# Rescheduling of the chunk, slot-transpose and gathered-row work over the dense expert blocks

A Trainium2 kernel in raw Bass, reviewed for correctness before it was run.

## The reference

~~~python
import math
import jax, jax.numpy as jnp
from jax import lax
import numpy as np
D_MODEL = 1024
BATCH = 1
SEQ = 128
DEPTH = 2
DEC_BATCH = 1
DEC_SEQ = 512
PAST_LEN = 128
GRID_W = 64
HEAD_DIM = 64
N_Q_HEADS = 8
N_KV_HEADS = 2
Q_PER_KV = N_Q_HEADS // N_KV_HEADS
ATTN_WIDTH = N_Q_HEADS * HEAD_DIM
KV_WIDTH = N_KV_HEADS * HEAD_DIM
WINDOW = 128
BLOCK = 128
ROPE_BASE = 10000.0
ROT_AXIS = HEAD_DIM // 2
SG_GROUPS = 8
SG_CHUNK = 128
SG_WIDTH = D_MODEL - ATTN_WIDTH
SG_GROUP_DIM = SG_WIDTH // SG_GROUPS
IN_WIDTH = ATTN_WIDTH + 2 * KV_WIDTH + 2 * SG_WIDTH
SPLITS = (ATTN_WIDTH, ATTN_WIDTH + KV_WIDTH, ATTN_WIDTH + 2 * KV_WIDTH,
          ATTN_WIDTH + 2 * KV_WIDTH + SG_WIDTH)
PEER_HEADS = 8
PEER_KEYS = 128
PEER_EXPERTS = PEER_KEYS * PEER_KEYS
PEER_QDIM = 256
PEER_HALF = PEER_QDIM // 2
PEER_TOPK = 16
TOKEN_BLOCK = 128
LN_EPS = 1e-5
NEG_INF = -1e30
DEEPNORM_ALPHA = (2.0 * DEPTH) ** 0.25
DEEPNORM_BETA = (8.0 * DEPTH) ** -0.25
kernel_name = 'hymba_gmlp_swa_peer_deepnorm_step'
def layer_norm(x, g, b):
    xf = x.astype(jnp.float32)
    mu = jnp.mean(xf, axis=-1, keepdims=True)
    var = jnp.mean(jnp.square(xf - mu), axis=-1, keepdims=True)
    return ((xf - mu) * lax.rsqrt(var + LN_EPS) * g.astype(jnp.float32)
            + b.astype(jnp.float32)).astype(x.dtype)
def modulation(cond, w_mod, b_mod):
    m = jax.nn.silu(cond) @ w_mod + b_mod
    return jnp.split(m[..., None, :], 6, axis=-1)
def axial_rope(n_tokens):
    rows = n_tokens // GRID_W
    row = jnp.repeat(jnp.arange(rows), GRID_W).astype(jnp.float32)
    col = jnp.tile(jnp.arange(GRID_W), rows).astype(jnp.float32)
    inv_freq = 1.0 / (ROPE_BASE ** (jnp.arange(0, ROT_AXIS, 2, dtype=jnp.float32) / ROT_AXIS))
    ang_r = row[:, None] * inv_freq[None, :]
    ang_c = col[:, None] * inv_freq[None, :]
    return (jnp.cos(ang_r), jnp.sin(ang_r), jnp.cos(ang_c), jnp.sin(ang_c))
def _rotate(xh, cos, sin):
    x1, x2 = jnp.split(xh, 2, axis=-1)
    cos = cos[:, None, :]
    sin = sin[:, None, :]
    return jnp.concatenate([x1 * cos - x2 * sin, x1 * sin + x2 * cos], axis=-1)
def apply_axial_rope(x, rope):
    cr, sr, cc, sc = rope
    xf = x.astype(jnp.float32)
    out = jnp.concatenate([_rotate(xf[..., :ROT_AXIS], cr, sr),
                           _rotate(xf[..., ROT_AXIS:], cc, sc)], axis=-1)
    return out.astype(x.dtype)
def project_heads(h, w_in):
    B, T = h.shape[0], h.shape[1]
    p = h @ w_in
    q, k, v, su, sv = jnp.split(p, SPLITS, axis=-1)
    q = q.reshape(B, T, N_Q_HEADS, HEAD_DIM)
    k = k.reshape(B, T, N_KV_HEADS, HEAD_DIM)
    v = v.reshape(B, T, N_KV_HEADS, HEAD_DIM)
    return q, k, v, jax.nn.gelu(su), jax.nn.gelu(sv)
def sink_probs(logits, sink):
    s = jnp.broadcast_to(sink.astype(jnp.float32)[:, :, None, None], logits.shape[:-1] + (1,))
    p = jax.nn.softmax(jnp.concatenate([s, logits], axis=-1), axis=-1)
    return p[..., 1:]
def context_attention(q, k, v, sink):
    B, S = q.shape[0], q.shape[1]
    nb = S // BLOCK
    scale = HEAD_DIM ** -0.5
    qb = q.reshape(B, nb, BLOCK, N_KV_HEADS, Q_PER_KV, HEAD_DIM).transpose(1, 0, 2, 3, 4, 5)
    def one_block(qi):
        logits = jnp.einsum('bqkgd,bskd->bkgqs', qi, k).astype(jnp.float32) * scale
        p = sink_probs(logits, sink)
        return jnp.einsum('bkgqs,bskd->bqkgd', p.astype(v.dtype), v)
    o = lax.map(one_block, qb)
    return o.transpose(1, 0, 2, 3, 4, 5).reshape(B, S, ATTN_WIDTH)
def latent_attention(q, k, v, k_ctx, v_ctx, sink):
    B, T = q.shape[0], q.shape[1]
    nb = T // BLOCK
    scale = HEAD_DIM ** -0.5
    qb = q.reshape(B, nb, BLOCK, N_KV_HEADS, Q_PER_KV, HEAD_DIM)
    def band(x):
        xp = jnp.pad(x, ((0, 0), (BLOCK, BLOCK), (0, 0), (0, 0)))
        xp = xp.reshape(B, nb + 2, BLOCK, N_KV_HEADS, HEAD_DIM)
        return jnp.concatenate([xp[:, :-2], xp[:, 1:-1], xp[:, 2:]], axis=2)
    kb, vb = band(k), band(v)
    qpos = jnp.arange(nb)[:, None] * BLOCK + jnp.arange(BLOCK)[None, :]
    kpos = jnp.arange(nb)[:, None] * BLOCK - BLOCK + jnp.arange(3 * BLOCK)[None, :]
    mask = ((jnp.abs(qpos[:, :, None] - kpos[:, None, :]) <= WINDOW)
            & (kpos[:, None, :] >= 0) & (kpos[:, None, :] < T))
    lb = jnp.einsum('bnqkgd,bnjkd->bnkgqj', qb, kb).astype(jnp.float32) * scale
    lb = jnp.where(mask[None, :, None, None], lb, NEG_INF)
    lc = jnp.einsum('bnqkgd,blkd->bnkgql', qb, k_ctx).astype(jnp.float32) * scale
    p = sink_probs(jnp.concatenate([lb, lc], axis=-1), sink)
    pb = p[..., :3 * BLOCK].astype(v.dtype)
    pc = p[..., 3 * BLOCK:].astype(v.dtype)
    o = (jnp.einsum('bnkgqj,bnjkd->bnqkgd', pb, vb)
         + jnp.einsum('bnkgql,blkd->bnqkgd', pc, v_ctx))
    return o.reshape(B, T, ATTN_WIDTH)
def spatial_gating(u, v, ln_g, ln_b, w_s, b_s):
    B, T = u.shape[0], u.shape[1]
    v = layer_norm(v, ln_g, ln_b)
    vc = v.reshape(B, T // SG_CHUNK, SG_CHUNK, SG_GROUPS, SG_GROUP_DIM)
    s = jnp.einsum('gpq,bnqgc->bnpgc', w_s, vc) + b_s.T[:, :, None]
    return u * s.reshape(B, T, SG_WIDTH)
def peer(h, w_q, key1, key2, u_tab, v_tab):
    B, T, D = h.shape
    n = B * T
    x = h.reshape(n, D)
    q = (x @ w_q).reshape(n, PEER_HEADS, 2, PEER_HALF).astype(jnp.float32)
    s1 = jnp.einsum('nhd,kd->nhk', q[:, :, 0], key1.astype(jnp.float32))
    s2 = jnp.einsum('nhd,kd->nhk', q[:, :, 1], key2.astype(jnp.float32))
    t1, i1 = lax.top_k(s1, PEER_TOPK)
    t2, i2 = lax.top_k(s2, PEER_TOPK)
    cand = (t1[..., :, None] + t2[..., None, :]).reshape(n, PEER_HEADS, PEER_TOPK * PEER_TOPK)
    cand_idx = (i1[..., :, None] * PEER_KEYS + i2[..., None, :]).reshape(n, PEER_HEADS, PEER_TOPK * PEER_TOPK)
    top, pos = lax.top_k(cand, PEER_TOPK)
    idx = jnp.take_along_axis(cand_idx, pos, axis=-1)
    g = jax.nn.softmax(top, axis=-1)
    nblk = n // TOKEN_BLOCK
    def experts(args):
        xb, ib, gb = args
        a = jnp.einsum('thkd,td->thk', u_tab[ib], xb)
        w = (jax.nn.gelu(a.astype(jnp.float32)) * gb).astype(xb.dtype)
        return jnp.einsum('thk,thkd->td', w, v_tab[ib])
    out = lax.map(experts, (x.reshape(nblk, TOKEN_BLOCK, D),
                            idx.reshape(nblk, TOKEN_BLOCK, PEER_HEADS, PEER_TOPK),
                            g.reshape(nblk, TOKEN_BLOCK, PEER_HEADS, PEER_TOPK)))
    return out.reshape(B, T, D)
def post_norm_residual(x, y, gate, g, b):
    return layer_norm(DEEPNORM_ALPHA * x + gate * y, g, b)
def trunk_layer(x, mod, lw, rope, ctx_kv):
    (w_in, sg_ln_g, sg_ln_b, w_s, b_s, sink, w_o, ln1_g, ln1_b,
     peer_wq, peer_k1, peer_k2, peer_u, peer_v, ln2_g, ln2_b) = lw
    shift1, scale1, gate1, shift2, scale2, gate2 = mod
    h = x * (1.0 + scale1) + shift1
    q, k, v, su, sv = project_heads(h, w_in)
    sink = sink.reshape(N_KV_HEADS, Q_PER_KV)
    if ctx_kv is None:
        attn = context_attention(q, k, v, sink)
    else:
        q = apply_axial_rope(q, rope)
        k = apply_axial_rope(k, rope)
        attn = latent_attention(q, k, v, ctx_kv[0], ctx_kv[1], sink)
    sg = spatial_gating(su, sv, sg_ln_g, sg_ln_b, w_s, b_s)
    y = jnp.concatenate([attn, sg], axis=-1) @ w_o
    x = post_norm_residual(x, y, gate1, ln1_g, ln1_b)
    h = x * (1.0 + scale2) + shift2
    x = post_norm_residual(x, peer(h, peer_wq, peer_k1, peer_k2, peer_u, peer_v), gate2, ln2_g, ln2_b)
    return x, k, v
def setup_inputs(seed: int = 0) -> dict:
    key = jax.random.key(seed)
    ks = jax.random.split(key, 32)
    f32 = jnp.float32
    nrm = lambda k, shape, s: (jax.random.normal(k, shape, f32) * s)
    D = D_MODEL
    return {
        'x_prompt': nrm(ks[0], (BATCH, SEQ, D), 1.0),
        'x_sample': nrm(ks[1], (DEC_BATCH, DEC_SEQ, D), 1.0),
        'cache_k': nrm(ks[2], (DEC_BATCH, DEPTH, PAST_LEN, N_KV_HEADS, HEAD_DIM), 1.0),
        'cache_v': nrm(ks[3], (DEC_BATCH, DEPTH, PAST_LEN, N_KV_HEADS, HEAD_DIM), 1.0),
        'c': nrm(ks[4], (DEC_BATCH, D), 1.0),
        'c_ctx': nrm(ks[5], (D,), 1.0),
        'w_mod': nrm(ks[6], (DEPTH, D, 6 * D), D ** -0.5),
        'b_mod': nrm(ks[7], (DEPTH, 6 * D), 0.02),
        'w_in': nrm(ks[8], (DEPTH, D, IN_WIDTH), D ** -0.5),
        'sg_ln_g': 1.0 + nrm(ks[9], (DEPTH, SG_WIDTH), 0.02),
        'sg_ln_b': nrm(ks[10], (DEPTH, SG_WIDTH), 0.02),
        'w_s': nrm(ks[11], (DEPTH, SG_GROUPS, SG_CHUNK, SG_CHUNK), SG_CHUNK ** -0.5),
        'b_s': nrm(ks[12], (DEPTH, SG_GROUPS, SG_CHUNK), 0.02),
        'attn_sink': nrm(ks[13], (DEPTH, N_Q_HEADS), 0.1),
        'w_o': nrm(ks[14], (DEPTH, D, D), D ** -0.5 * DEEPNORM_BETA),
        'ln1_g': 1.0 + nrm(ks[15], (DEPTH, D), 0.02),
        'ln1_b': nrm(ks[16], (DEPTH, D), 0.02),
        'peer_wq': nrm(ks[17], (DEPTH, D, PEER_HEADS * PEER_QDIM), D ** -0.5),
        'peer_k1': nrm(ks[18], (DEPTH, PEER_KEYS, PEER_HALF), PEER_HALF ** -0.5),
        'peer_k2': nrm(ks[19], (DEPTH, PEER_KEYS, PEER_HALF), PEER_HALF ** -0.5),
        'peer_u': nrm(ks[20], (DEPTH, PEER_EXPERTS, D), D ** -0.5),
        'peer_v': nrm(ks[21], (DEPTH, PEER_EXPERTS, D), DEEPNORM_BETA),
        'ln2_g': 1.0 + nrm(ks[22], (DEPTH, D), 0.02),
        'ln2_b': nrm(ks[23], (DEPTH, D), 0.02),
    }
def reference(x_prompt, x_sample, cache_k, cache_v, c, c_ctx, w_mod, b_mod, w_in, sg_ln_g, sg_ln_b,
              w_s, b_s, attn_sink, w_o, ln1_g, ln1_b, peer_wq, peer_k1, peer_k2, peer_u, peer_v,
              ln2_g, ln2_b):
    rope = axial_rope(x_sample.shape[1])
    xp = x_prompt
    xs = x_sample
    new_k = []
    new_v = []
    for l in range(DEPTH):
        lw = (w_in[l], sg_ln_g[l], sg_ln_b[l], w_s[l], b_s[l], attn_sink[l], w_o[l], ln1_g[l], ln1_b[l],
              peer_wq[l], peer_k1[l], peer_k2[l], peer_u[l], peer_v[l], ln2_g[l], ln2_b[l])
        mod_ctx = modulation(c_ctx, w_mod[l], b_mod[l])
        mod_lat = modulation(c, w_mod[l], b_mod[l])
        xp, k_l, v_l = trunk_layer(xp, mod_ctx, lw, None, None)
        new_k.append(k_l)
        new_v.append(v_l)
        xs, _, _ = trunk_layer(xs, mod_lat, lw, rope, (cache_k[:, l], cache_v[:, l]))
    state_k = jnp.stack(new_k, axis=1)
    state_v = jnp.stack(new_v, axis=1)
    return (xp, xs, state_k, state_v)
_drawn_inputs = setup_inputs
def setup_inputs(seed=0):
    import zlib
    import numpy as np
    out = dict(_drawn_inputs(seed))
    spreads = {}
    factors = {'sg_ln_g': 4.285, 'sg_ln_b': 4.36, 'b_s': 4.445, 'attn_sink': 55.798}
    for name, (base, spread) in spreads.items():
        noise = np.random.default_rng([zlib.crc32(name.encode()), seed]).standard_normal(out[name].shape)
        drawn = base * np.exp(spread * noise) if base else spread * noise
        out[name] = __import__('jax').numpy.asarray(drawn.astype(out[name].dtype))
    for name, factor in factors.items():
        out[name] = (out[name] * factor).astype(out[name].dtype)
    return out
~~~

## The kernel before

This version passed the check below.

Parts that the change does not touch are left out, as marked.

~~~python
from contextlib import ExitStack
import concourse.bass as bass
from concourse import mybir
F32 = mybir.dt.float32
U32 = mybir.dt.uint32
ALU = mybir.AluOpType
ACT = mybir.ActivationFunctionType
AX = mybir.AxisListType
P = 128
D = 1024
DC = D // P
DEPTH = 2
TILES = 5
GROUPS = {"P": [0], "S": [1, 2, 3, 4]}
LATENT = TILES - 1
GATHERED = [0, 1, 2]
SEARCHED = [0, 1, 3, 4, 2]
U_DENSE = [3, 4]
V_DENSE = [3, 4, 1]
TOKENS = len(U_DENSE) * P
HEADS = 8
HD = 64
KV = 2
AW = HEADS * HD
SGG = 8
KEYS = 128
EXPERTS = KEYS * KEYS
TOPK = 16
PH = 8
SLOTS = PH * TOPK
ALPHA = (2.0 * DEPTH) ** 0.25
EPS = 1e-5
NEG = -8e30
LOWEST = -3.4e38
WR = 8
MR = 3
MODS = DEPTH * 3
MW = 4 * 512
M_COLS = 32
GP = 8
COLS = 512
IN_COLS = [(0, 512), (512, 256), (768, 512), (1280, 512)]
QUAD = 4
SUB = 16
SUBS = len(V_DENSE) * P // SUB
ACT_SUBS = TOKENS // SUB
CHUNKS = P // QUAD
LAST = 4
AHEAD = 3
BATCHES = KEYS // 2
ACT_BUFS = 4
ACTS_LATE = 5
OH_BUFS = 5
OH_AHEAD = OH_BUFS - 1
ACT_SIDE = QUAD - 1
PV_EARLY = 64
PV_LATE = 80
V_DONE = KEYS - 1
FRONT_USES = 80
def blocks(t):
    return [[0, 1, 4], [0, 1, 2, 4], [1, 2, 3, 4], [4, 2, 3]][t]
def runs(keyb):
    out = []
    for i, kb in enumerate(keyb):
        if out and out[-1][1] + out[-1][2] == kb and kb != 4:
            out[-1][2] += 1
        else:
            out.append([i, kb, 1])
    return out
def mask_cols(group, t):
    if group == "P":
        return 0, P
    return [(2 * P, 5 * P), (P, 5 * P), (P, 5 * P), (0, 3 * P)][t]
SLOT_BLOCKS = {51: 3, 80: 4, 106: 1}
CHUNK_BLOCKS = [(3, 53, 26), (4, 82, 23), (1, 108, 15)]
def u_order():
    order = []
    for b in range(KEYS):
        order.append(("u", b))
        if b in SLOT_BLOCKS:
            order.append(("slT", SLOT_BLOCKS[b]))
        for k, first, blocks in CHUNK_BLOCKS:
            order += [("g", k, q) for q in range(CHUNKS) if first + blocks * q // CHUNKS == b]
    return order
def gates_with(i):
    ends = [first + blocks * q // CHUNKS for _, first, blocks in CHUNK_BLOCKS
            for q in range(SUB // QUAD - 1, CHUNKS, SUB // QUAD)]
    return [part for part, b in enumerate(ends) if (b + 9) // 2 == i]
def stage_of(part):
    places = [part % 2 if part < 4 else (2, 0, 1)[(part - 4) % 3] for part in range(part + 1)]
    return places[part], places[:part].count(places[part])
def dense_tail():
    order = [(b, t) for b in range(KEYS - LAST) for t in range(len(V_DENSE))]
    return order + [(b, t) for t in range(len(V_DENSE)) for b in range(KEYS - LAST, KEYS)]
PLACED = [[stage_of(part)[0] for part in range(SUBS)].count(place) for place in range(3)]
ACC = ["P0", "P1", "P2", "P3", "O", "V"]
ROWS = [("u", 0, 0, SLOTS), ("v", 0, 0, PV_EARLY), ("u", 1, 0, SLOTS), ("v", 0, PV_EARLY, PV_LATE),
        ("v", 0, PV_LATE, SLOTS), ("u", 2, 0, SLOTS),
        ("v", 2, 0, SLOTS)]
FINISHED = [0, 2, 3, 4, 1]
MOD_BANKS = ["O", "O", "P3", "O", "O", "P3"]
LAYER_ROWS = sum(hi - lo for _, _, lo, hi in ROWS)
MOD_T = {0: ("begin", "V"), 3: ("turned", "V")}
def mod_layer(i):
    return i // 4
def mod_steps(point, l):
    if l == 0 and point == "begin":
        return range(0, 8)
    if l == 0 and point == "summed":
        return range(28, 30)
    if point in ("begin", "summed", "turned"):
        return range(0)
    kind, n = point
    if kind == "in":
        return range(32 * l + 2 * n + 8 * (1 - l), 32 * l + 2 * n + 8 * (1 - l) + 2)
    if kind == "head":
        return range(32 * l + 8 + n + 8 * (1 - l), 32 * l + 9 + n + 8 * (1 - l))
    if l == 0 and kind == "out":
        return range(24 + 2 * n, 26 + 2 * n)
    if l == 0 and kind == "query" and n < 2:
        return range(30 + n, 31 + n)
    return range(0)
MOD_ADDED = [{"begin": 0, "projected": 1, "attended": 2, "summed": 3}, {"projected": 4, "attended": 5}]
def plan_jobs(l):
# ... lines 125 to 174 left out
    for job in u_order():
        jobs.append((job, {"u": f"P{job[1] % 4}", "slT": "O", "g": f"T{job[-1] % 2}"}[job[0]]))
    jobs += [(("acc", t, half), ACC[2 * t + half]) for t in range(len(V_DENSE)) for half in range(2)]
    return jobs
BANK, NTH, TOTAL = {}, {}, {}
# ... lines 180 to 191 left out
def row_at(l, phase, k, row):
    nth = l * len(GATHERED + [0, 2]) * SLOTS
    for ph, tile, lo, hi in ROWS:
        if (ph, tile) == (phase, k) and lo <= row < hi:
# ... lines 196 to 199 left out
def build(nc, x_prompt, x_sample, cache_k, cache_v, cond, w_mod, b_mod, w_in, sg_ln_g, sg_ln_b,
          w_sT, b_sT, attn_sink, w_o, ln1_g, ln1_b, peer_wq, keysT, peer_u, peer_v, peer_uT, peer_vB, ln2_g, ln2_b, consts,
          y_prompt, y_sample, state_k, state_v):
    mod_rows = nc.dram_tensor("mod_rows", (DEPTH, 2, 4, D), F32, kind="Internal").ap()
    acts_d = nc.dram_tensor("acts_d", (DEPTH, KEYS // 4, P, 4 * TOKENS), F32, kind="Internal").ap()
    gate_d = nc.dram_tensor("gate_d", (DEPTH, KEYS // 8, P, SUBS, 8 * SUB), F32, kind="Internal").ap()
# ... lines 206 to 208 left out
    with ExitStack() as ctx:
        def sb(name, shape, dt=F32):
            return ctx.enter_context(nc.sbuf_tensor(name, shape, dt))
        def sem(name):
            return ctx.enter_context(nc.semaphore(name))
# ... lines 214 to 237 left out
        hots = [dense_h2[:, 0:D], dense_h2[:, D:2 * D]] + [row3[:, i, :] for i in range(3)]
        oh_a = [h[:, 0:512].rearrange("p (t n) -> p t n", t=QUAD) for h in hots]
        oh_b = [h[:, 512:1024].rearrange("p (t n) -> p t n", t=QUAD) for h in hots]
        act_in = dense_h2.rearrange("p (s b n) -> p s b n", s=2, b=4)
        gate_in = [area[:, 2048:5120].rearrange("p (s e t) -> p s e t", s=SUBS, t=SUB),
                   hT[:, 0:6, :].rearrange("p c n -> p (c n)").rearrange("p (s e t) -> p s e t", s=SUBS, t=SUB)]
        wexp_T = area[:, 5120:6144].rearrange("p (b n) -> p b n", b=4)
        qT = sb("qT", [P, 4, P])
# ... lines 246 to 274 left out
        part = left[:].bitcast(U32).rearrange("p (h j) -> p h j", h=PH)
        first = left[:].rearrange("p (h j) -> p h j", h=PH)
        hi = sb("hi", [P, PH, TOPK])
        lo = sb("lo", [P, PH, TOPK])
# ... lines 279 to 286 left out
        act_st = [a.rearrange("p (b n) -> p b n", b=2) for a in (
            late[:, 0:512], late[:, 512:1024], probs[:, 1, :], k_sb[:, 0:4, :].rearrange("p t n -> p (t n)"))]
        eidx = sb("eidx", [P, len(GATHERED), SLOTS], U32)
        gsm = sb("gsm", [P, 4, PH, TOPK])
        gsum = sb("gsum", [P, PH])
        dots = sb("dots", [P, len(GATHERED), SLOTS])
        def weights_of(k):
            return dots[:, k, :].rearrange("p (h j) -> p h j", h=PH)
# ... lines 295 to 308 left out
        bank = {b: ctx.enter_context(nc.psum_tensor(b, [P, 512], F32))
# ... lines 310 to 360 left out
        def _(sp):
# ... lines 362 to 364 left out
            for l in range(DEPTH):
# ... lines 366 to 379 left out
                slot = l * FRONT_USES
                ends = []
                wu = 0
                for gi, g in enumerate(GROUPS):
# ... lines 384 to 387 left out
                    for kind, n, w, c0, width in plan:
# ... lines 389 to 404 left out
                        for q in range(4):
                            if len(ends) >= WR:
                                sp.wait_ge(*ends[len(ends) - WR])
                            elif l and len(ends) == WR - 1:
                                sp.wait_ge(full[BANK["acc", 2, 1]], full_at(("acc", 2, 1), l - 1))
                            elif l:
                                sp.wait_ge(v_done, l * V_DONE - WR + len(ends) + 2)
                            sp.dma_start(w_ring[:, slot % WR, :, 0:width],
                                         chunks(w)[l, :, 2 * q:2 * q + 2, c0:c0 + width]
                                         ).then_inc(w_full[slot % WR], 16)
                            if q < 3:
                                wu += 1
                                ends.append((w_used, l * 60 + wu))
                            else:
                                job = (kind, g, 4 * n + 3) if kind == "query" else (kind, g, n, last)
                                ends.append((full[BANK[job]], full_at(job, l)))
                            slot += 1
                    if g == "P":
# ... lines 423 to 430 left out
                def store_gates(part):
                    n, q = divmod(part, SUBS // len(V_DENSE))
                    for last in (4 * q + 2, 4 * q + 3):
                        job = ("g", V_DENSE[n], last)
# ... lines 435 to 438 left out
                for i in range(KEYS // 2):
                    if i < WR // 2:
                        for end in ends[len(ends) - WR + 2 * i:len(ends) - WR + 2 * i + 2]:
                            sp.wait_ge(*end)
                    else:
                        b = 2 * i - WR + 1
# ... lines 445 to 554 left out
        def _(pe):
            pe.wait_ge(built, 6)
            taken_slots = [0]
            for l in range(DEPTH):
# ... lines 559 to 612 left out
                def project_out(g, t, ws):
                    last = t == len(GROUPS[g]) - 1
                    for n in range(2):
                        job = ("out", g, n, t)
                        out = begin(job)
                        for q in range(4):
# ... lines 619 to 623 left out
                            if q == 3:
                                finish(mm, job)
                            elif last:
                                mm.then_inc(w_used, 1)
                        modulation(("out", n))
# ... lines 629 to 643 left out
                def score(g, t, h):
# ... lines 645 to 649 left out
                    a = HD * (h // 4)
                    for i, kb, n in runs(blocks(t) if g == "S" else [0]):
                        mm = pe.matmul(out[:, i * P:(i + n) * P], qT_of[t % 2][a:a + HD, h % 4, :],
                                       kT[a:a + HD, kb:kb + n, :].rearrange("p t n -> p (t n)"), start=True, stop=True)
                    finish(mm, job)
                def weigh(g, t, kv):
                    keyb = blocks(t) if g == "S" else [0]
                    out = begin(("attn", g, t)) if kv == 0 else bank[BANK["attn", g, t]]
                    taken(("pT", g, t, 4 * kv + 2))
# ... lines 659 to 679 left out
                def attend(g):
                    nt = len(GROUPS[g])
                    heads = [(t, h) for t in range(nt) for h in range(HEADS)]
                    for n, (t, h) in enumerate(heads):
# ... lines 684 to 688 left out
                        pe.wait_ge(share_ready, l * (TILES * HEADS) + (GROUPS[g][t] * HEADS + h + 1))
                        for i in range(len(blocks(t)) if g == "S" else 1):
                            mm = pe.transpose(out[:, i * P:(i + 1) * P], exps[h % 4][:, i * P:(i + 1) * P], ident[:])
                        finish(mm, job)
# ... lines 693 to 703 left out
                for g, tiles in GROUPS.items():
                    nt = len(tiles)
                    modulation("begin")
                    if l:
                        pe.wait_ge(x_done, x_of(l - 1, 0) if g == "P" else x_at(l, 0))
                    elif g == "P":
                        pe.wait_ge(const_in, 16 * 2)
                    else:
# ... lines 712 to 771 left out
                for job in u_order():
                    out = begin(job)
                    k = job[1]
                    if job[0] == "u":
                        pe.wait_ge(block_full[k // 2 % (WR // 2)], 16 * (l * (KEYS * 2 // WR) + k // WR + 1))
                        w = uv_ring[:, k // 2 % (WR // 2), k % 2, :]
                        for c in range(DC):
                            mm = pe.matmul(out[:, 0:TOKENS], w[:, c * P:(c + 1) * P], hT[:, c, TOKENS:2 * TOKENS],
                                           start=c == 0, stop=c == DC - 1)
                    elif job[0] == "slT":
                        pe.wait_ge(slots_ready, l * len(V_DENSE) + V_DENSE.index(k) + 1)
                        for i, src in enumerate((kept[0], kept[1], weights_of(1)) if k == 1 else (r1[:], r2[:], gsm[:, 3])):
                            mm = pe.transpose(out[:, i * P:(i + 1) * P], src.rearrange("p h j -> p (h j)"), ident[:])
                    else:
                        n = V_DENSE.index(k) * CHUNKS + job[2]
                        pe.wait_ge(oh_ready, l * (len(V_DENSE) * CHUNKS) + n + 1)
                        if k in U_DENSE:
                            pe.wait_ge(oha_ready, l * (len(U_DENSE) * CHUNKS) + n + 1)
                        for j in range(QUAD):
                            mm = pe.matmul(out[:, j * P:(j + 1) * P], oh_b[n % OH_BUFS][:, j, :], oh_a[n % OH_BUFS][:, j, :],
                                           start=True, stop=True)
                    finish(mm, job)
                for t in range(len(V_DENSE)):
                    for half in range(2):
                        begin(("acc", t, half))
                for b, t in dense_tail():
# ... lines 798 to 803 left out
                    for half in range(2):
                        mm = pe.matmul(bank[ACC[2 * t + half]][:, :], w, uv_ring[:, b // 2 % (WR // 2), b % 2, half * 512:(half + 1) * 512],
                                       start=b == 0, stop=b == KEYS - 1)
                        if b == KEYS - 1:
                            finish(mm, ("acc", t, half))
                    if t == len(V_DENSE) - 1 and b < KEYS - 1:
                        mm.then_inc(v_done, 1)
        @block.scalar
        def _(act):
# ... lines 813 to 815 left out
            for l in range(DEPTH):
# ... lines 817 to 894 left out
                def gelu_dots(k):
                    b, uses = row_at(l, "u", k, SLOTS - 1)
                    act.wait_ge(row_used[b], uses + 2)
                    act.activation(dots[:, k, :], dots[:, k, :], ACT.Gelu_apprx_tanh).then_inc(gelu_done, 1)
# ... lines 899 to 934 left out
                        if j < 2 * PH:
                            job = ("query", g, j)
                            act.activation(qh[:, j % 2, 0:nt * P], ready(job)[:, 0:nt * P], ACT.Copy
                                           ).then_inc(emptied[BANK[job]], 1)
                        if j:
                            job = ("keys", g, j - 1)
                            src = ready(job)
                            if g == "S":
                                act.activation(scores[:, :, j - 1, :], src[:, P:4 * P].rearrange("p (t n) -> p t n", n=P),
                                               ACT.Copy)
                                if j > 8:
                                    act.wait_ge(key_used, l * (2 * PH) + (j - 8))
                            act.activation(key_ring[:, (j - 1) % 8, :] if g == "S" else prompt_keys[:, j - 1, :], src[:, 0:P],
                                           ACT.Copy).then_inc(emptied[BANK[job]], 1)
                            if j == 4:
                                modulation("turned")
                def scaled_hots(k, q):
                    n = V_DENSE.index(k) * CHUNKS + q
                    for j in range(ACT_SIDE):
                        t = q * QUAD + j
                        act.activation(oh_a[n % OH_BUFS][:, j, :], iota128, ACT.Abs, bias=slotT[:, 0, t:t + 1], scale=-1.0
                                       ).then_inc(oha_far, 1)
                    act.wait_ge(oha_far, (l * len(U_DENSE) * CHUNKS + n + 1) * ACT_SIDE)
                    for j in range(ACT_SIDE):
                        t = q * QUAD + j
                        ins = act.activation(oh_a[n % OH_BUFS][:, j, :], oh_a[n % OH_BUFS][:, j, :], ACT.Relu,
                                             scale=slotT[:, 3, t:t + 1], bias=slotT[:, 2, t:t + 1])
                    ins.then_inc(oha_ready, 1)
                for job in u_order():
                    if job[0] == "u":
                        b = job[1]
                        if b % 2 == 0 and b // 2 >= ACT_BUFS:
                            act.wait_ge(act_out[b // 2 % ACT_BUFS],
                                        16 * (l * (BATCHES // ACT_BUFS) + b // 2 // ACT_BUFS))
                        act.activation(act_st[b // 2 % ACT_BUFS][:, b % 2, :], ready(job)[:, 0:TOKENS], ACT.Gelu_apprx_tanh
                                       ).then_inc(emptied[BANK[job]], 1)
                        if b == 20:
                            top_softmax(1)
                        if b == 45:
                            top_softmax(3)
                        if b == 68:
                            top_softmax(4)
                        if b == 104:
                            gelu_dots(1)
                    elif job[0] == "slT":
                        k = job[1]
                        out = ready(job)
                        if k in U_DENSE:
                            act.activation(slotT[:, 3, :], out[:, 2 * P:3 * P], ACT.Copy, scale=-1.0)
                            act.activation(slotT[:, 0:3, :].rearrange("p a n -> p (a n)"), out[:, 0:3 * P], ACT.Copy
                                           ).then_inc(emptied[BANK[job]], 1)
                            act.wait_ge(emptied[BANK[job]], emptied_at(job, l))
                            for q in range(OH_AHEAD):
                                scaled_hots(k, q)
                        else:
                            act.activation(slotT[:, 0:3, :].rearrange("p a n -> p (a n)"), out[:, 0:3 * P], ACT.Copy
                                           ).then_inc(emptied[BANK[job]], 1)
                    else:
                        _, k, q = job
                        s, col = divmod(V_DENSE.index(k) * CHUNKS + q, SUB // QUAD)
                        place, before = stage_of(s)
                        if col == 0 and before:
                            act.wait_ge(gate_out[place], 32 * (l * PLACED[place] + before))
                        st = gate_st[place].rearrange("p c (e t) -> p c e t", t=SUB)[:, :, :, col * QUAD:(col + 1) * QUAD]
                        act.activation(st, ready(job)[:, :].rearrange("p (t c e) -> p c e t", t=QUAD, c=DC), ACT.Copy
                                       ).then_inc(emptied[BANK[job]], 1)
                        if k in U_DENSE and q + OH_AHEAD < CHUNKS:
                            scaled_hots(k, q + OH_AHEAD)
                        if col == SUB // QUAD - 1:
                            act.wait_ge(emptied[BANK["g", k, q - 1]], emptied_at(("g", k, q - 1), l))
                            act.wait_ge(emptied[BANK[job]], emptied_at(job, l))
                            act.dma_start(gate_d[l].rearrange("(c h) p s n -> h s p c n", h=2)[0, s],
                                          gate_st[place][:, :, 0:P]).then_inc(gate_out[place], 16)
                for b in range(KEYS):
                    act.wait_ge(gate_ld[b // 8 % 2], 16 * (l * (KEYS // 16) + b // 16 + 1))
                    if b >= 4:
                        act.wait_ge(v_done, l * V_DONE + b - 3)
                    act.activation(wdot_T[:, b % 4, :].rearrange("p (s t) -> p s t", t=SUB),
                                   gate_in[b // 8 % 2][:, ACT_SUBS:SUBS, b % 8, :], ACT.Copy).then_inc(wdot_ready, 1)
                    if b == 24:
                        top_softmax(2)
                    if b == 80:
                        gelu_dots(2)
        @block.vector
        def _(dve):
            for b in bank:
                dve.sem_inc(emptied[b], 1)
            for s in row_used:
                dve.sem_inc(s, 1)
            dve.sem_inc(x_done, 1)
            dve.memset(m_bias, 0.0).then_inc(bias_clear, 1)
            dve.wait_ge(const_in, 16 * 2)
            for l in range(DEPTH):
                chain = [0]
                def link(ins):
                    chain[0] += 1
                    ins.then_inc(vchain, 1)
                    dve.wait_ge(vchain, chain[0])
                def note(ins):
                    chain[0] += 1
                    ins.then_inc(vchain, 1)
                def ready(job):
                    dve.wait_ge(full[BANK[job]], full_at(job, l))
                    return bank[BANK[job]]
                def empty(ins, job):
                    ins.then_inc(emptied[BANK[job]], 1)
                    dve.wait_ge(emptied[BANK[job]], emptied_at(job, l))
                def modulation(point):
                    i = MOD_ADDED[l].get(point)
                    if g != "P" or i is None:
                        return
                    dve.wait_ge(m_bias_in[i % 2], 16 * 4 * (i // 2 + 1))
                    if i - 2 in MOD_T:
                        dve.wait_ge(full[BANK["modT", i - 2]], full_at(("modT", i - 2), 0))
                    elif i >= 2:
                        dve.wait_ge(mod_stored[(i - 2) // 3][(i - 2) % 3 - 1], 16 * 4)
                    out = ready(("mod", i))
                    for half in range(2):
                        rows = slice(64 * half, 64 * half + 64)
                        scale = (4 * i % 12 + 2 * half) // 2 in (1, 4)
                        ins = dve.scalar_tensor_tensor(m_sum[rows, i % 2, :], out[rows, :], 1.0 if scale else 0.0,
                                                       m_bias[rows, i % 2, :], ALU.add, ALU.add)
                    empty(ins, ("mod", i))
                def layer_norm_stats(src, width):
# ... lines 1059 to 1076 left out
                def finish_tile(k, total, layer):
# ... lines 1078 to 1080 left out
                    dve.wait_ge(x_done, x_of(layer, k))
                def finish_gathered(k):
                    b, uses = row_at(l, "v", k, SLOTS - 1)
                    dve.wait_ge(row_used[b], uses + 2)
                    dve.wait_ge(row3_in, 48 * (l + 1))
# ... lines 1086 to 1088 left out
                    finish_tile(k, acc[k], l)
                def dot_rows(k, lo, hi):
                    for row in range(lo, hi):
                        b, uses = row_at(l, "u", k, row)
# ... lines 1093 to 1096 left out
                def prompt_rows(n):
                    dot_rows(0, prompt_row[0], prompt_row[0] + n)
                    prompt_row[0] += n
                def add_rows(k, lo, hi):
                    for row in range(lo, hi):
                        b, uses = row_at(l, "v", k, row)
# ... lines 1103 to 1149 left out
                def split_positions():
# ... lines 1151 to 1155 left out
                    link(dve.scalar_tensor_tensor(hi[:], pos[:], -48.0, hi[:], ALU.add, ALU.max))
                    note(dve.tensor_scalar(first, hi[:], 8.0, 8.0, ALU.mult, ALU.add))
                    link(dve.tensor_scalar(lo[:], hi[:], 4.0, 24.0, ALU.mult, ALU.add))
                    link(dve.scalar_tensor_tensor(first, hi[:], 16.0, first, ALU.mult, ALU.min))
                    link(dve.tensor_tensor(first, first, lo[:], ALU.min))
                    link(dve.scalar_tensor_tensor(first, hi[:], 48.0, first, ALU.add, ALU.min))
                    link(dve.tensor_tensor(lo[:], pos[:], first, ALU.subtract))
                def pick(k, half, which):
                    src = (hi, lo)[which]
# ... lines 1165 to 1178 left out
                def expert_numbers(k):
                    a, b = kept if k == 1 else (r1[:], r2[:])
                    number = tmp[:, 0:SLOTS].rearrange("p (h j) -> p h j", h=PH)
                    link(dve.scalar_tensor_tensor(number, a, 128.0, b, ALU.mult, ALU.add))
                    dve.tensor_scalar(eidx[:, k, :].rearrange("p (h j) -> p h j", h=PH), number,
                                      float(l * EXPERTS), None, ALU.add).then_inc(idx_ready, 1)
                    dve.wait_ge(idx_ready, l * len(GATHERED) + k + 1)
                def choose(k, step):
                    if step == 0:
                        best_pairs(0)
                    elif step == 1:
                        best_pairs(1)
                        softmax_in(k)
                    elif step == 2:
                        split_positions()
                        pick(k, 0, 0)
                    elif step == 3:
                        pick(k, 0, 1)
                        pick(k, 1, 0)
                    elif step == 4:
                        pick(k, 1, 1)
                    elif k in GATHERED:
                        expert_numbers(k)
                def choosing(k, i):
                    if i < 2 * PH:
                        half_keys(i, scores[:, k - 2, i, :], None)
                    elif i < 2 * PH + 6:
                        choose(k, i - 2 * PH)
                def slots_out(k):
# ... lines 1208 to 1211 left out
                    dve.sem_inc(slots_ready, 1)
                def one_hots(k, q):
                    n = V_DENSE.index(k) * CHUNKS + q
                    if q == 0:
                        dve.wait_ge(emptied["O"], emptied_at(("slT", k), l))
                    if n >= OH_BUFS:
                        pk, pq = divmod(n - OH_BUFS, CHUNKS)
                        old = ("g", V_DENSE[pk], pq)
                        dve.wait_ge(full[BANK[old]], full_at(old, l))
                    ts = slice(q * QUAD, (q + 1) * QUAD)
                    ins = dve.tensor_tensor(oh_b[n % OH_BUFS], slotT[:, 1, ts].unsqueeze(2).to_broadcast([P, QUAD, KEYS]),
                                            iota128.unsqueeze(1).to_broadcast([P, QUAD, KEYS]), ALU.is_equal)
                    for j in range(ACT_SIDE if k in U_DENSE else 0, QUAD):
                        t = q * QUAD + j
                        ins = dve.tensor_scalar(oh_a[n % OH_BUFS][:, j, :], iota128, slotT[:, 0, t:t + 1],
                                                slotT[:, 2, t:t + 1], ALU.is_equal, ALU.mult)
                    ins.then_inc(oh_ready, 1)
                def weights_T(b):
                    dve.wait_ge(act_ld[b // 4 % 2], 16 * (l * (KEYS // 8) + b // 8 + 1))
                    dve.wait_ge(gate_ld[b // 8 % 2], 16 * (l * (KEYS // 16) + b // 16 + 1))
                    if b >= 4:
                        dve.wait_ge(v_done, l * V_DONE + b - 3)
                    dve.tensor_tensor(wexp_T[:, b % 4, :].rearrange("p (s t) -> p s t", t=SUB),
                                      act_in[:, b // 4 % 2, b % 4, :].rearrange("p (s t) -> p s t", t=SUB),
                                      gate_in[b // 8 % 2][:, 0:ACT_SUBS, b % 8, :], ALU.mult).then_inc(w_ready, 1)
                def gated_sum(t):
# ... lines 1238 to 1241 left out
                def close_tile(t, layer):
                    finish_tile(V_DENSE[t], h2[:, 2 + t, :], layer)
                def rotate(src, dst, t, nh, perm):
                    n = nh * HD
# ... lines 1246 to 1266 left out
                def take_qk(g, n, t):
                    job = ("in", g, n, t)
                    out = ready(job)
                    if n == 0 and g == "S":
                        empty(rotate(out[:, :], q_sb[:, t, :], t, HEADS, True), job)
                    elif n == 0:
                        empty(dve.tensor_copy(q_sb[:, t, :].rearrange("p (b a d) -> p a b d", a=2, d=HD),
                                              out[:, :].rearrange("p (a b d) -> p a b d", a=2, d=HD)), job)
# ... lines 1275 to 1358 left out
                for gi, (g, tiles) in enumerate(GROUPS.items()):
# ... lines 1360 to 1365 left out
                    if l and not latent:
                        for t in range(1, len(V_DENSE)):
                            close_tile(t, l - 1)
                    if latent:
                        prompt_rows(28)
                    modulation("projected")
                    dve.wait_ge(layer_in, (l + 1) * (16 * 8))
                    attend(g)
                    modulation("attended")
                    if latent:
                        prompt_rows(GP)
                    dve.wait_ge(rows_in, (2 * l + (gi + 1)) * 48)
                    for t in range(nt):
                        for n in range(2):
                            residual(g, n, t)
                        norm_modulate(g, t)
                    if latent:
                        prompt_rows(SLOTS - 28 - 40 - GP)
                    modulation("summed")
                    for j in range(2 * PH):
                        if latent and j == 8:
                            expert_weights(0)
                        if latent and j >= 8:
                            add_rows(0, 8 * (j - 8), 8 * (j - 7))
                        first_tile_keys(g, j)
                    for step in range(6):
                        choose(tiles[0], step)
                for i in range(2 * PH + 6):
                    dot_rows(1, 16 * i // 22, 16 * (i + 1) // 22)
                    choosing(3, i)
                slots_out(3)
                for i in range(2 * PH + 6):
                    dot_rows(1, 16 + 16 * i // 22, 16 + 16 * (i + 1) // 22)
                    one_hots(3, i)
                    choosing(4, i)
                slots_out(4)
                for i in range(10):
                    one_hots(3, 22 + i)
                    dot_rows(1, 32 + i, 33 + i)
                dot_rows(1, 42, 50)
                for i in range(CHUNKS):
                    one_hots(4, i)
                    dot_rows(1, 50 + 78 * i // CHUNKS, 50 + 78 * (i + 1) // CHUNKS)
                slots_out(1)
                for i in range(CHUNKS):
                    one_hots(1, i)
                    add_rows(0, PV_EARLY + i // 2, PV_EARLY + (i + 1) // 2)
                for b in range(KEYS):
                    weights_T(b)
                    if b < 32:
                        add_rows(0, PV_LATE + 3 * b // 2, PV_LATE + 3 * (b + 1) // 2)
                        choosing(2, b)
                    elif b < 80:
                        if b == 32:
                            finish_gathered(0)
                        dot_rows(2, (b - 32) * 8 // 3, (b - 31) * 8 // 3)
                    else:
                        if b == 80:
                            expert_weights(2)
                        add_rows(2, (b - 80) * 8 // 3, (b - 79) * 8 // 3)
                finish_gathered(2)
                for t in range(len(V_DENSE)):
                    gated_sum(t)
                    if l == DEPTH - 1 or t == 0:
                        close_tile(t, l)
                dve.sem_clear(vchain)
_OUTS = [((1, 128, 1024), 'float32'), ((1, 512, 1024), 'float32'),
         ((1, 2, 128, 2, 64), 'float32'), ((1, 2, 128, 2, 64), 'float32')]
def _constants():
    import numpy as np
    grid_w, axis = 64, HD // 2
    pos = np.arange(512)
    inv = (1.0 / (np.float32(10000.0) ** (np.arange(0, axis, 2, dtype=np.float32) / np.float32(axis)))).astype(np.float32)
    cos, sin = [], []
    for where in (pos // grid_w, pos % grid_w):
        ang = where.astype(np.float32)[:, None] * inv[None, :]
        cos += [np.cos(ang), np.cos(ang)]
        sin += [-np.sin(ang), np.sin(ang)]
    both = np.stack([np.concatenate(cos, 1), np.concatenate(sin, 1)]).astype(np.float32)
    both = both.reshape(2, 4, P, HD).transpose(2, 0, 1, 3).reshape(P, -1)
    return np.concatenate([both, np.tile(np.arange(KEYS, dtype=np.float32), (P, 1))], 1)
def kernel(**inputs):
    import numpy as np
    import concourse.bacc as bacc
    from concourse.bass_utils import run_bass_kernel_spmd as run
    a = {name: np.asarray(v) for name, v in inputs.items()}
    laid = {
        "x_prompt": a["x_prompt"], "x_sample": a["x_sample"], "cache_k": a["cache_k"], "cache_v": a["cache_v"],
        "cond": np.concatenate([np.stack([a["c_ctx"], a["c"][0]]).reshape(2, DC, P).transpose(2, 1, 0),
                                np.zeros((P, DC, M_COLS - 2), np.float32)], 2),
        "w_mod": a["w_mod"],
        "b_mod": a["b_mod"],
        "w_in": a["w_in"], "sg_ln_g": a["sg_ln_g"], "sg_ln_b": a["sg_ln_b"],
        "w_sT": a["w_s"].transpose(0, 3, 1, 2), "b_sT": a["b_s"].transpose(0, 2, 1),
        "attn_sink": a["attn_sink"],
        "w_o": np.concatenate([a["w_o"][:, 0:AW].reshape(DEPTH, KV, HEADS // KV, HD, D).transpose(0, 2, 1, 3, 4)
                               .reshape(DEPTH, AW, D), a["w_o"][:, AW:]], 1), "ln1_g": a["ln1_g"], "ln1_b": a["ln1_b"],
# ... lines 1463 to 1473 left out
    for name, v in laid.items():
        v = np.ascontiguousarray(v)
        arrays[f"in_{name}_dram"] = v
        args.append(nc.dram_tensor(f"in_{name}_dram", v.shape, mybir.dt.from_np(v.dtype), kind="ExternalInput").ap())
    for i, (shape, dtype) in enumerate(_OUTS):
        args.append(nc.dram_tensor(f"out_{i}_dram", shape, mybir.dt.from_np(np.dtype(dtype)),
# ... lines 1480 to 1484 left out
~~~

## The change

The change retimes the PEER phase so that Vector, Scalar and Tensor work line up better. Tile 3's one-hot chunks are spread at one per block while tile 4 is being searched, and the remaining ten are packed two per block afterwards. The slot transposes, softmaxes and GELU of the dots move to matching blocks. Nine search steps of tile 2 move ahead of the dense value loop, and the gathered rows of tiles 0 and 2 are divided anew over blocks 0 to 18, 19 to 70 and 71 to 122, so that the last tile closes before the loop ends.

~~~diff
--- before.py
+++ after.py
@@ -55,9 +55,15 @@
 ACT_SIDE = QUAD - 1
 PV_EARLY = 64
 PV_LATE = 80
 V_DONE = KEYS - 1
+SEARCHED_EARLY = 9
+LAST_U = 19
+LAST_V = 71
+LAST_END = 123
 FRONT_USES = 80
+def part_of(rows, b, first, end):
+    return rows * (b - first) // (end - first)
 def blocks(t):
     return [[0, 1, 4], [0, 1, 2, 4], [1, 2, 3, 4], [4, 2, 3]][t]
 def runs(keyb):
     out = []
@@ -70,22 +76,26 @@
 def mask_cols(group, t):
     if group == "P":
         return 0, P
     return [(2 * P, 5 * P), (P, 5 * P), (P, 5 * P), (0, 3 * P)][t]
-SLOT_BLOCKS = {51: 3, 80: 4, 106: 1}
-CHUNK_BLOCKS = [(3, 53, 26), (4, 82, 23), (1, 108, 15)]
+SLOT_BLOCKS = {56: 3, 81: 4, 108: 1}
+SEARCH_CHUNKS = 22
+def chunk_block(k, q):
+    if k == 3:
+        return 58 + q if q < SEARCH_CHUNKS else 81 + (q - SEARCH_CHUNKS) // 2
+    first, blocks = {4: (87, 21), 1: (110, 15)}[k]
+    return first + blocks * q // CHUNKS
 def u_order():
     order = []
     for b in range(KEYS):
         order.append(("u", b))
         if b in SLOT_BLOCKS:
             order.append(("slT", SLOT_BLOCKS[b]))
-        for k, first, blocks in CHUNK_BLOCKS:
-            order += [("g", k, q) for q in range(CHUNKS) if first + blocks * q // CHUNKS == b]
+        for k in V_DENSE:
+            order += [("g", k, q) for q in range(CHUNKS) if chunk_block(k, q) == b]
     return order
 def gates_with(i):
-    ends = [first + blocks * q // CHUNKS for _, first, blocks in CHUNK_BLOCKS
-            for q in range(SUB // QUAD - 1, CHUNKS, SUB // QUAD)]
+    ends = [chunk_block(k, q) for k in V_DENSE for q in range(SUB // QUAD - 1, CHUNKS, SUB // QUAD)]
     return [part for part, b in enumerate(ends) if (b + 9) // 2 == i]
 def stage_of(part):
     places = [part % 2 if part < 4 else (2, 0, 1)[(part - 4) % 3] for part in range(part + 1)]
     return places[part], places[:part].count(places[part])
@@ -967,15 +977,15 @@
                             act.wait_ge(act_out[b // 2 % ACT_BUFS],
                                         16 * (l * (BATCHES // ACT_BUFS) + b // 2 // ACT_BUFS))
                         act.activation(act_st[b // 2 % ACT_BUFS][:, b % 2, :], ready(job)[:, 0:TOKENS], ACT.Gelu_apprx_tanh
                                        ).then_inc(emptied[BANK[job]], 1)
-                        if b == 20:
+                        if b == 30:
                             top_softmax(1)
-                        if b == 45:
+                        if b == 51:
                             top_softmax(3)
-                        if b == 68:
+                        if b == 75:
                             top_softmax(4)
-                        if b == 104:
+                        if b == 107:
                             gelu_dots(1)
                     elif job[0] == "slT":
                         k = job[1]
                         out = ready(job)
@@ -1010,11 +1020,11 @@
                     if b >= 4:
                         act.wait_ge(v_done, l * V_DONE + b - 3)
                     act.activation(wdot_T[:, b % 4, :].rearrange("p (s t) -> p s t", t=SUB),
                                    gate_in[b // 8 % 2][:, ACT_SUBS:SUBS, b % 8, :], ACT.Copy).then_inc(wdot_ready, 1)
-                    if b == 24:
+                    if b == 17 - SEARCHED_EARLY + 2:
                         top_softmax(2)
-                    if b == 80:
+                    if b == LAST_V:
                         gelu_dots(2)
         @block.vector
         def _(dve):
             for b in bank:
@@ -1398,10 +1408,10 @@
                     dot_rows(1, 16 + 16 * i // 22, 16 + 16 * (i + 1) // 22)
                     one_hots(3, i)
                     choosing(4, i)
                 slots_out(4)
-                for i in range(10):
-                    one_hots(3, 22 + i)
+                for i in range(CHUNKS - SEARCH_CHUNKS):
+                    one_hots(3, SEARCH_CHUNKS + i)
                     dot_rows(1, 32 + i, 33 + i)
                 dot_rows(1, 42, 50)
                 for i in range(CHUNKS):
                     one_hots(4, i)
@@ -1409,22 +1419,26 @@
                 slots_out(1)
                 for i in range(CHUNKS):
                     one_hots(1, i)
                     add_rows(0, PV_EARLY + i // 2, PV_EARLY + (i + 1) // 2)
+                for i in range(SEARCHED_EARLY):
+                    choosing(2, i)
                 for b in range(KEYS):
                     weights_T(b)
-                    if b < 32:
-                        add_rows(0, PV_LATE + 3 * b // 2, PV_LATE + 3 * (b + 1) // 2)
-                        choosing(2, b)
-                    elif b < 80:
-                        if b == 32:
+                    if b < LAST_U:
+                        add_rows(0, PV_LATE + part_of(SLOTS - PV_LATE, b, 0, LAST_U),
+                                 PV_LATE + part_of(SLOTS - PV_LATE, b + 1, 0, LAST_U))
+                        choosing(2, SEARCHED_EARLY + b)
+                    elif b < LAST_V:
+                        if b == LAST_U:
                             finish_gathered(0)
-                        dot_rows(2, (b - 32) * 8 // 3, (b - 31) * 8 // 3)
-                    else:
-                        if b == 80:
+                        dot_rows(2, part_of(SLOTS, b, LAST_U, LAST_V), part_of(SLOTS, b + 1, LAST_U, LAST_V))
+                    elif b < LAST_END:
+                        if b == LAST_V:
                             expert_weights(2)
-                        add_rows(2, (b - 80) * 8 // 3, (b - 79) * 8 // 3)
-                finish_gathered(2)
+                        add_rows(2, part_of(SLOTS, b, LAST_V, LAST_END), part_of(SLOTS, b + 1, LAST_V, LAST_END))
+                    elif b == LAST_END:
+                        finish_gathered(2)
                 for t in range(len(V_DENSE)):
                     gated_sum(t)
                     if l == DEPTH - 1 or t == 0:
                         close_tile(t, l)
~~~

## The check

The check is the build for the chip, then a run in the instruction-level simulator with its race detector on. The run must end, and the outputs must be finite and agree with the reference within bounds. The ways it can end:

A. it passes
B. a data race: two accesses to the same memory (SBUF, PSUM or DRAM) that nothing orders, a PSUM bank conflict among them
C. a semaphore race: a wait that different increments can meet, or an increment or clear that is not ordered with a wait and can change what the wait sees
D. deadlock or hang: instructions wait on each other for ever, whether the build finds the cycle, the simulator stops, or the run times out
E. NaN or inf turns up in an output or on the way
F. wrong values: finite, but they differ from the reference by more than the check allows
G. a read of memory that was never written or still holds another tile's data, or an access out of bounds
H. the build refuses the kernel: no space, an operand or instruction that the hardware rules do not allow, or a check of the builder such as low-precision accumulation
I. the chip stops the program with an error

## The review, before the run

**Row split in the value loop.** `part_of` telescopes: 48 rows over b 0..18, 128 over 19..70 and 128 over 71..122. Each range begins at zero and ends at the full count, and the order still follows `ROWS`. `finish_gathered(2)` runs once, at b = 123. Safe.

**Search of tile 2.** `choosing(2, 0..8)` runs before the loop and `choosing(2, 9 + b)` inside it. Steps 9..21 fall at b = 0..12 and later calls do nothing. `expert_numbers(2)` therefore precedes the first `dot_rows(2, ...)` at b = 19. The early steps read `scores[:, 0]`, and tiles 3 and 4 already ran the same helpers during the u phase.

**ACT against DVE in the value loop.** `top_softmax(2)` sits at b = 10 and its input comes at DVE b = 8. DVE at b = 8 needs `v_done` of 5, which ACT's first ten products allow. `gelu_dots(2)` at ACT b = 71 needs the rows that end at DVE b = 70. No cycle.

**Earlier softmax and GELU positions.** `top_softmax(4)` at block 75 needs `choosing(4, 17)`. That follows `one_hots(3, 17)`, which waits for chunk 12 at block 70. `gelu_dots(1)` at 107 needs `one_hots(4, 31)`, which waits for chunk 26 at block 104. Both close.

**Gate stores.** The last part ends at block 124, so `gates_with` now reaches i = 66 where it reached 65 before. The SP code that consumes values past 63 is left out, so this is a smaller open point.

**Place of least trust: `SLOT_BLOCKS` 81 against `chunk_block(3, q)`.** Chunks 0..21 of tile 3 sit at blocks 58..79, and chunks 22..31 at 81..85. `u_order` appends `("slT", 4)` right after `("u", 81)` and before the chunks of that block. The order is therefore slT 4, then g(3,22) to g(3,31). Before the change tile 3's last chunk was at block 78 and slT 4 at 80, so every chunk of tile 3 was past when the transpose came.

`slotT` is a single buffer. At slT 4 ACT writes `slotT[:, 3, :]` and `slotT[:, 0:3, :]`. DVE issues `slots_out(4)` and only then `one_hots(3, SEARCH_CHUNKS + i)`, which reads `slotT[:, 1, ts]` and columns of `slotT[:, 0]` and `slotT[:, 2]`.

ACT's copy is ordered after PE's transposes, and those only after `slots_ready`, which precedes DVE's reads for chunks 22 and up. No semaphore runs from those reads to ACT's write, or from the write to the reads for chunks 22 to 28. The old path was oh_ready, then PE g(3,31), then `full`, then ACT; it no longer exists. The Trainium skill's "Trainium Architecture — The Big Picture" says engines are ordered only by semaphores. Whichever side goes first, the pair is unordered.

The one-hot ring breaks too. `scaled_hots(4, 0)` has n = 32 and writes `oh_a[32 % 5]`, which is slot 2. That slot holds chunk 22, scaled but not yet known to be consumed. `scaled_hots` has no wait of its own against PE and relied on `ready(("g", k, q))` of the earlier chunks.

ACT then blocks itself. By slT 4 it has run `scaled_hots(3, 0..25)`, giving 26 × 3 = 78 increments of `oha_far`. `scaled_hots(4, 0)` adds 3, making 81, and waits for (32 + 1) × 3 = 99. The missing increments belong to `scaled_hots(3, 26..31)`, later in ACT's own stream. PE then stalls at g(3,24) for bank T0, which only ACT empties, and DVE stalls at `one_hots(3, 29)`.

So this version cannot pass. The open question is which report comes first. The unordered `slotT` accesses and the `oh_a[2]` overwrite happen while engines still move. The hang shows only when everything has stopped, so a detector that checks each access reports the race first.

Chances: A 2%, B 57%, C 2%, D 35%, E 1%, F 2%, G 1%, H 0%, I 0%.

Forecast: B.

## The result

The version failed with a data race.

~~~text
RaceCondition: Single-core race (core 0)
WRITE(qT) without proper synchronization with prior op READ(qT) which is Activation instruction #573, but this WRITE is only synchronized with Activation instructions through #572.
Prior Instruction I-17409 : ACT Activation wait:S[oha_far]>=78 out=[dt.float32@h2_set+3072:[[5120, 128], [1, 128]]] in=[dt.float32@h2_set+3072:[[5120, 128], [1, 128]], dt.float32@qT_set+356:[[512, 128], [1, 1]], dt.float32@qT_set+484:[[512, 128], [1, 1]], 0] func=ActivationFunctionType.Relu 
Current Instruction I-17418 : ACT Activation wait:S[full_O]>=12 out=[dt.float32@qT_set+384:[[512, 128], [1, 128]]] in=[dt.float32@O_set+256:[[512, 128], [1, 128]], 0, -1, 0] func=ActivationFunctionType.Copy 
~~~

## The repair

A later version passed the same check. Against the failing version:

~~~diff
--- before.py
+++ after.py
@@ -71,24 +71,24 @@
         if out and out[-1][1] + out[-1][2] == kb and kb != 4:
             out[-1][2] += 1
         else:
             out.append([i, kb, 1])
     return out
 def mask_cols(group, t):
     if group == "P":
         return 0, P
     return [(2 * P, 5 * P), (P, 5 * P), (P, 5 * P), (0, 3 * P)][t]
-SLOT_BLOCKS = {56: 3, 81: 4, 108: 1}
+SLOT_BLOCKS = {53: 3, 81: 4, 107: 1}
 SEARCH_CHUNKS = 22
 def chunk_block(k, q):
     if k == 3:
-        return 58 + q if q < SEARCH_CHUNKS else 81 + (q - SEARCH_CHUNKS) // 2
-    first, blocks = {4: (87, 21), 1: (110, 15)}[k]
+        return 55 + q if q < SEARCH_CHUNKS else 76 + (q - SEARCH_CHUNKS) // 2
+    first, blocks = {4: (83, 24), 1: (109, 14)}[k]
     return first + blocks * q // CHUNKS
 def u_order():
     order = []
     for b in range(KEYS):
         order.append(("u", b))
         if b in SLOT_BLOCKS:
             order.append(("slT", SLOT_BLOCKS[b]))
         for k in V_DENSE:
             order += [("g", k, q) for q in range(CHUNKS) if chunk_block(k, q) == b]
@@ -972,30 +972,32 @@
                     ins.then_inc(oha_ready, 1)
                 for job in u_order():
                     if job[0] == "u":
                         b = job[1]
                         if b % 2 == 0 and b // 2 >= ACT_BUFS:
                             act.wait_ge(act_out[b // 2 % ACT_BUFS],
                                         16 * (l * (BATCHES // ACT_BUFS) + b // 2 // ACT_BUFS))
                         act.activation(act_st[b // 2 % ACT_BUFS][:, b % 2, :], ready(job)[:, 0:TOKENS], ACT.Gelu_apprx_tanh
                                        ).then_inc(emptied[BANK[job]], 1)
-                        if b == 30:
+                        if b == 28:
                             top_softmax(1)
-                        if b == 51:
+                        if b == 48:
                             top_softmax(3)
-                        if b == 75:
+                        if b == 72:
                             top_softmax(4)
-                        if b == 107:
+                        if b == 105:
                             gelu_dots(1)
                     elif job[0] == "slT":
                         k = job[1]
                         out = ready(job)
                         if k in U_DENSE:
+                            if l or k != U_DENSE[0]:
+                                act.wait_ge(oha_ready, (l * len(U_DENSE) + V_DENSE.index(k)) * CHUNKS)
                             act.activation(slotT[:, 3, :], out[:, 2 * P:3 * P], ACT.Copy, scale=-1.0)
                             act.activation(slotT[:, 0:3, :].rearrange("p a n -> p (a n)"), out[:, 0:3 * P], ACT.Copy
                                            ).then_inc(emptied[BANK[job]], 1)
                             act.wait_ge(emptied[BANK[job]], emptied_at(job, l))
                             for q in range(OH_AHEAD):
                                 scaled_hots(k, q)
                         else:
                             act.activation(slotT[:, 0:3, :].rearrange("p a n -> p (a n)"), out[:, 0:3 * P], ACT.Copy
                                            ).then_inc(emptied[BANK[job]], 1)
@@ -1383,20 +1385,22 @@
                     attend(g)
                     modulation("attended")
                     if latent:
                         prompt_rows(GP)
                     dve.wait_ge(rows_in, (2 * l + (gi + 1)) * 48)
                     for t in range(nt):
                         for n in range(2):
                             residual(g, n, t)
                         norm_modulate(g, t)
+                        if latent and t + 1 < nt:
+                            prompt_rows(4)
                     if latent:
-                        prompt_rows(SLOTS - 28 - 40 - GP)
+                        prompt_rows(SLOTS - 28 - 40 - GP - 12)
                     modulation("summed")
                     for j in range(2 * PH):
                         if latent and j == 8:
                             expert_weights(0)
                         if latent and j >= 8:
                             add_rows(0, 8 * (j - 8), 8 * (j - 7))
                         first_tile_keys(g, j)
                     for step in range(6):
                         choose(tiles[0], step)
~~~

## Which parts matter

Each of these was run through the same check:

- the repair without its part at lines 981 to 987 (from `if b == 30:`) of the failing version: passed the check
- the repair without its part at lines 993 to 993 (from `act.activation(slotT[:, 3, :], out[:, 2 * P:3 * P], ACT.Copy, scale=-1`) of the failing version: passed the check
- the repair without its part at lines 1392 to 1393 (from `if latent:`) of the failing version: passed the check
- only the part of the repair at lines 84 to 85 (from `return 58 + q if q < SEARCH_CHUNKS else 81 + (q - SEARCH_CHUNKS) // 2`) of the failing version: deadlocked ("DeadlockException: Deadlock detected! / simulate(): machine quiescent with 19 timeline(s) still parked — deadlock: /   core 0 I-17103: parked on SemWait { wait: SyncWait { sync_type: semaphore, id: 104, ant_name: Some("full_T0"), wait_mode: sem_ge_imm, wait_value: Some(56), wait_reg: None }, receive_overhead_ns: 8 }")
- only the part of the repair at lines 993 to 993 (from `act.activation(slotT[:, 3, :], out[:, 2 * P:3 * P], ACT.Copy, scale=-1`) of the failing version: deadlocked ("DeadlockException: Deadlock detected! / simulate(): machine quiescent with 29 timeline(s) still parked — deadlock: /   core 0 I-17419: parked on SemWait { wait: SyncWait { sync_type: semaphore, id: 163, ant_name: Some("oha_ready"), wait_mode: sem_ge_imm, wait_value: Some(32), wait_reg: None }, receive_overhead_ns: 8 }")
- the repair without its part at lines 80 to 80 (from `SLOT_BLOCKS = {56: 3, 81: 4, 108: 1}`) of the failing version: deadlocked ("DeadlockException: Deadlock detected! / simulate(): machine quiescent with 19 timeline(s) still parked — deadlock: /   core 0 I-17103: parked on SemWait { wait: SyncWait { sync_type: semaphore, id: 104, ant_name: Some("full_T0"), wait_mode: sem_ge_imm, wait_value: Some(56), wait_reg: None }, receive_overhead_ns: 8 }")

## Why

**Order of the jobs.** `SLOT_BLOCKS = {56: 3, 81: 4, 108: 1}` puts the slot transpose of tile 4 at block 81. `chunk_block` returns `81 + (q - SEARCH_CHUNKS) // 2` for chunks 22 to 31 of tile 3, so those fall at blocks 81 to 85. `u_order` appends the "slT" job of a block before its "g" jobs. The order in PE and ACT is therefore slT 4 first, then g(3,22) to g(3,31). Yet `slotT` is one buffer and still belongs to tile 3.

**The reported pair.** Both instructions are on ACT.
- The prior one is a Relu in `scaled_hots`. It reads offsets 356 = 2·128 + 100 and 484 = 3·128 + 100, which are the bias column `slotT[:, 2, t]` and the scale column `slotT[:, 3, t]` with t = 100. Since t = q·4 + j, this is q = 25, j = 0. Its wait, `oha_far` ≥ 78, is (25 + 1)·3, so l = 0.
- The current one has scale -1 and writes 128 elements from offset 384. It is the first copy at slT 4, into `slotT[:, 3, :]`, and it overlaps the scale at 484.

The tool gives these offsets under the name qT. The definition of `slotT` is left out, but the numbers fit a view of `qT`.

**Why nothing orders them.** By slT 4, ACT has scaled chunks 0 to 3 and then q + 4 after each g(3,q) up to q = 21, so up to chunk 25. The wait for 78 proves that chunk 25's three Abs are done, which fits "through #572". Its Relus start at #573. Only the last of them signals, through `oha_ready`. The waiter is PE before g(3,25), and that job stands after slT 4. PE's `full_O` signal therefore carries nothing about chunk 25 back to ACT.

Before the change, ACT passed `ready(("g", 3, 31))` ahead of slT 4. PE had waited for `oha_ready` ≥ 32 for that job, which closed the chain.

**A hang behind the race.** After the copy, `scaled_hots(4, 0)` has n = 32 and waits for 33·3 = 99, while `oha_far` stands at 78 + 3 = 81. The missing increments come from chunks 26 to 31, later in ACT's own code.

**The repair.** Lines 80 and 84 to 85 remove the fault together. Tile 3's chunks now run over blocks 55 to 80 and slT 4 stays at 81. Tile 4's chunks end at 83 + 23 = 106, ahead of slT 1 at 107. This cures the cause, since the old slots are finished with before they are overwritten.

By the code the two edits need each other. With the chunk edit alone, g(3,0) is at block 55 and slT 3 at 56. ACT stands first at g(3,0), whose one-hots need the slots that come later, and the run deadlocked on `full_T0` ≥ 56. The repair without line 80 deadlocked at the same instruction and value.

The added `oha_ready` wait is not needed, because the repair without it passed. Alone it deadlocks: ACT parks for 32 at slT 4 while chunks 26 to 31 come later in ACT's code. The new softmax and GELU blocks and the `prompt_rows` split have nothing to do with the fault, since the repair passed with each of them left out in turn.

**Not settled.** Lines 80 and 84 to 85 alone, without the other three parts, were not run. The new `SLOT_BLOCKS` with the old `chunk_block` was not run; by the numbers it keeps slT 4 ahead of g(3,22). By the code DVE's reads of `slotT` for chunks 22 to 28 are also unordered against ACT's copy, and DVE would then stall at chunk 29 in the hang, but the tool stopped before naming them.

## On a chip

The kernel would do harm on a chip: by the code, ACT overwrites tile 3's slots while six chunks are still to be scaled, and then waits for 99 on `oha_far`, which only ACT raises and which stands at 81, so the core hangs. Whether the reported pair alone would damage data is not shown: the Trainium skill's "TensorE: Matmul & The Clock Gate" calls ACT strict FIFO, and the stale results in "VectorE: DVE Perf Modes" are for reads after writes, not for a write after a read.

## The review in hindsight

The review was right in letter and place. The deciding step was to compare `SLOT_BLOCKS` 81 with `chunk_block(3, q)` and to read from `u_order` that slT 4 comes before g(3,22). It also named the lost chain, "oh_ready, then PE g(3,31), then `full`, then ACT", and counted 81 against 99 on `oha_far`.

The real flaw is the pair. It looked for conflicts across engines only: DVE's reads of `slotT` against ACT's copy, and the reuse of `oh_a[2]`. The detector's first report was ACT against itself, the Relu of chunk 25 against the copy into `slotT[:, 3, :]`. The `oh_a[2]` reuse stands after that copy in ACT's code, so it could not come first.

The code gave a hint: `act.wait_ge(oha_far, ...)` between the Abs and the Relu, and `act.wait_ge(emptied[BANK[job]], ...)` after the slot copies, show that this kernel does not take ACT's program order as ordering. The lost chain should also have been named as `oha_ready`, since that is what covers the Relus.

Putting the race ahead of the hang was sound: the copy stands before the first `scaled_hots(4, 0)` wait.

## What to carry to other kernels

When a schedule table is retimed, list for each single buffer the block of its last reader and the block of its next writer, and check that the writer is later with the order inside one block included, and that it waits for a signal given after that reader. An ordering that goes through another engine, here ACT to PE by `oha_ready` and back by `full`, disappears when the job that carries it moves behind the writer, and it can leave one engine racing with itself. A wait added at the writer cannot mend an order in which the awaited increments come later in the same engine's code: here the run with that wait alone ended in a deadlock at the wait.
